# A change to a kernel

A Trainium2 kernel in raw Bass. Each change is traced through the code before it is run; then its result is given, and at the end why.

## The inputs

From the reference program:

~~~python
D_MODEL = 1024
BATCH = 1
SEQ = 256
DEPTH = 1
CTX_LEN = 256
GRID_W = 64
EPS = 1e-6
ATT_HEADS = 8
ATT_KV_HEADS = 2
ATT_GROUP = ATT_HEADS // ATT_KV_HEADS
ATT_HEAD_DIM = 64
WINDOW = 128
ATT_BLOCK = 128
ROPE_BASE = 10000.0
ROPE_AXIS_DIM = ATT_HEAD_DIM // 2
ML_HEADS = 4
ML_V_DIM = 128
ML_QK_DIM = 64
ML_CHUNK = 64
ML_CONV = 3
ATT_WIDTH = ATT_HEADS * ATT_HEAD_DIM
ATT_KV_WIDTH = ATT_KV_HEADS * ATT_HEAD_DIM
ML_WIDTH = ML_HEADS * ML_V_DIM
ML_QK_WIDTH = ML_HEADS * ML_QK_DIM
ML_GATES = 4 * ML_HEADS
MIX_WIDTH = ATT_WIDTH + ML_WIDTH
FFN_HIDDEN = -(-8 * D_MODEL // (3 * 256)) * 256
COLS = (ATT_WIDTH, ATT_KV_WIDTH, ATT_KV_WIDTH, ML_QK_WIDTH, ML_QK_WIDTH, ML_WIDTH, ML_WIDTH, ML_GATES)
IN_WIDTH = sum(COLS)
SPLIT_AT = tuple(sum(COLS[:i + 1]) for i in range(len(COLS) - 1))
CHUNK = 64
N_META = 16
WINDOW_CHUNKS = WINDOW // CHUNK
GLA_HEADS = 4
GLA_DK = 64
GLA_DV = 128
GLA_GATE_RANK = 16
GLA_GATE_TEMP = 16.0
D_FF = 2816
GLA_QK = GLA_HEADS * GLA_DK
def setup_inputs(seed=0):
    out = dict(first_inputs(seed))
    for name, value in second_inputs(seed + 1).items():
        if name != "x":
            out[name + "_2"] = value
    return out
def setup_inputs(seed=0):
    import zlib
    import numpy as np
    out = dict(_drawn_inputs(seed))
    spreads = {}
    factors = {'attn_sink': 8.0,
     'g_mlstm_out': 3.269,
     'g_post_mix': 2.784,
     'g_post_ffn': 3.209,
     'ffn1_norm_2': 6.63,
     'mix_norm_2': 4.7,
     'gla_gate_b_2': 4.784,
     'gla_out_norm_2': 24.653,
     'att_sinks_2': 64.0,
     'ffn2_norm_2': 23.16}
    for name, (base, spread) in spreads.items():
        noise = np.random.default_rng([zlib.crc32(name.encode()), seed]).standard_normal(out[name].shape)
        drawn = base * np.exp(spread * noise) if base else spread * noise
        out[name] = __import__('jax').numpy.asarray(drawn.astype(out[name].dtype))
    for name, factor in factors.items():
        out[name] = (out[name] * factor).astype(out[name].dtype)
    return out
~~~

## The kernel

This version passes the check below. Parts that the changes do not touch are left out, as marked.

~~~python
from contextlib import ExitStack
import numpy as np
import concourse.bass as bass
from concourse import mybir
F32 = mybir.dt.float32
F32R = mybir.dt.float32r
U32 = mybir.dt.uint32
ACT = mybir.ActivationFunctionType
ALU = mybir.AluOpType
ds = bass.ds
P = 128
D = 1024
KD = D // P
T = 256
L = 256
META = 16
TM = META + T
# ... lines 18 to 21 left out
HD = 64
NHEAD = 8
HALF = KH // 2
SLOT = HALF * P
RING = 4
QS = -(HD ** -0.5)
V_C, V_BADA, V_NORM, V_CONV, V_GML, V_GB, V_GO = 0, 16, 64, 128, 140, 144, 146
V_SINK1, V_SINK2, V_BG, NV = 147, 155, 163, 164
N_PRE, N_POST, N_PREF, N_POSTF, N_F1, N_MIX, N_F2, N_FIN = range(8)
PHASES = [("ada1", 4), ("win0", 1), ("win1", 1), ("win2", 1), ("win3", 1), ("win4", 1), ("ada2", 7), ("wout", 2), ("ada3", 1),
# ... lines 32 to 34 left out
COUNT = dict(PHASES)
BASE, USE = {}, {}
# ... lines 37 to 39 left out
    BASE[_name], USE[_name] = _its[_name in ADA], _use
# ... lines 41 to 46 left out
def ring_lead(g):
    name = [n for n, _ in PHASES if n not in ADA and BASE[n] <= g][-1]
    return RING_AT[name] - BASE[name]
def shape_constants():
# ... lines 51 to 79 left out
    first = [a.reshape(P, -1) for a in (perm, np.cos(ang), np.sin(ang), win, ordf, ordb, low, sel, one_row)]
# ... lines 81 to 93 left out
def program(nc, dr, out):
    with ExitStack() as root:
        def sbuf(stack, name, shape, dt=F32):
            return stack.enter_context(nc.sbuf_tensor(name, shape, dt))
        def sem(name):
            return root.enter_context(nc.semaphore(name))
# ... lines 100 to 106 left out
        R = sbuf(root, "R", [P, KD, TM])
# ... lines 108 to 112 left out
        inv = sbuf(root, "inv", [P, 512])
# ... lines 114 to 178 left out
        ffn = ExitStack()
        nH = sbuf(ffn, "nH", [P, KD, TM], F32R)
        nL = sbuf(ffn, "nL", [P, KD, TM], F32R)
# ... lines 182 to 187 stand in the diff
        hbuf = sbuf(ffn2, "hbuf", [P, 2, TM])
        ffn2.close()
        blk2 = ExitStack()
# ... lines 191 to 195 left out
        glT = sbuf(blk2, "glT", [16, TM])
        kvraw2 = sbuf(blk2, "kvraw2", [P, 2, TM])
        gkT = sbuf(blk2, "gkT", [P, 2, TM])
        gqT = sbuf(blk2, "gqT", [P, 2, T])
        gvT = sbuf(blk2, "gvT", [P, 4, TM])
        qT2 = sbuf(blk2, "qT2", [P, 4, T])
        grT = sbuf(blk2, "grT", [P, 4, T])
        gab = sbuf(blk2, "gab", [P, 2 * KD, T])
# ... lines 204 to 220 left out
        acc = root.enter_context(nc.psum_tensor("acc", [P, 4, 512], F32))
        wk = root.enter_context(nc.psum_tensor("wk", [P, 4, 512], F32))
        vec_in, tok_in, cst_in, c1_in, c2_in = (sem(n) for n in ("vec_in", "tok_in", "cst_in", "c1_in", "c2_in"))
        raw_ready = [sem(f"raw_ready{j}") for j in range(RING)]
        hi_ready, lo_ready = sem("hi_ready"), sem("lo_ready")
        mm_done = sem("mm_done")
        acc_free = [sem("acc_free0"), sem("acc_free1")]
        act_chain, dve_chain = sem("act_chain"), sem("dve_chain")
        silu_ready, mods_ready = sem("silu_ready"), sem("mods_ready")
        ada_done, ada_row, ada_cols, ada_used = sem("ada_done"), sem("ada_row"), sem("ada_cols"), sem("ada_used")
        sq5_sum = sem("sq5_sum")
        sq_ready, ssq_ps, rms_ready = sem("sq_ready"), sem("ssq_ps"), sem("rms_ready")
# ... lines 233 to 238 stand in the diff
        s_ps, s_max, p_exp, p_norm = sem("s_ps"), sem("s_max"), sem("p_exp"), sem("p_norm")
        pt_ps, pt_ready, o_ps, oh_ready, ol_ready = (sem(n) for n in ("pt_ps", "pt_ready", "o_ps", "oh_ready", "ol_ready"))
        gt_log, lf_ready, rows_ps, rows_ready = sem("gt_log"), sem("lf_ready"), sem("rows_ps"), sem("rows_ready")
        wk_arg, wk_ready = sem("wk_arg"), sem("wk_ready")
        rope_ps, rope_ready, avt_ps, avz_ready = sem("rope_ps"), sem("rope_ready"), sem("avt_ps"), sem("avz_ready")
        mvt_ps, vtok_ready, conv_ready, mqk_ready = sem("mvt_ps"), sem("vtok_ready"), sem("conv_ready"), sem("mqk_ready")
        kt_ps, ktok_ready, ks_ps, ks_ready = sem("kt_ps"), sem("ktok_ready"), sem("ks_ps"), sem("ks_ready")
        kw_ready, cst_ps, cst_ready = sem("kw_ready"), sem("cst_ps"), sem("cst_ready")
        ms_ps, mb_ps, mw_ready, z_ready, e_ready = (sem(n) for n in ("ms_ps", "mb_ps", "mw_ready", "z_ready", "e_ready"))
        a_ready, qw_ready, nd_ps, nd_used = sem("a_ready"), sem("qw_ready"), sem("nd_ps"), sem("nd_used")
        hsum_ready, hsq_ready, hss_ps, hrms = sem("hsum_ready"), sem("hsq_ready"), sem("hss_ps"), sem("hrms")
        mlo_ready, mlh_ready, mll_ready = sem("mlo_ready"), sem("mlh_ready"), sem("mll_ready")
        z_ps, z_abs, z_ln, b_ready, eb_ready = (sem(n) for n in ("z_ps", "z_abs", "z_ln", "b_ready", "eb_ready"))
        bl_ready, ed_ready, kd_ready, qk_ready = sem("bl_ready"), sem("ed_ready"), sem("kd_ready"), sem("qk_ready")
        gvt_ps, gvt_ready, kdt_ps, kdt_ready = sem("gvt_ps"), sem("gvt_ready"), sem("kdt_ps"), sem("kdt_ready")
        kv_ps, st_ready, at_ps, at_ready = sem("kv_ps"), sem("st_ready"), sem("at_ps"), sem("at_ready")
# ... lines 255 to 260 stand in the diff
        GV_BANKS = [wk[:, 2, :], wk[:, 3, :], acc[:, 2, :], acc[:, 3, :], wk[:, 2, :]]
        MV_BANKS = {2: wk[:, 0, :], 3: wk[:, 1, :], 0: wk[:, 2, :], 1: wk[:, 3, :]}
        CST_BANKS = [wk[:, 1, :], wk[:, 2, :], acc[:, 2, :], acc[:, 3, :]]
# ... lines 264 to 266 left out
        def chunk(c):
            return (0, META) if c == 0 else (META + 64 * (c - 1), META + 64 * c)
# ... lines 269 to 275 left out
        def _(sp):
# ... lines 277 to 296 left out
            def down(name, w):
                with sp.Fori(0, COUNT[name]) as i:
                    for j in range(4):
                        rows = w[SLOT * (j % 2):SLOT * (j % 2) + SLOT, ds(256 * i + P * (j // 2), P)]
                        load(name, i, j, rows.rearrange("(k p) m -> p k m", p=P))
            def gate_up(name, wg, wu, up0, behind_ada=False):
                def iteration(i):
                    for j in range(4):
                        load(name, i, j, panel(wg, 256 * i, j) if j < 2 else panel(wu, 256 * i + up0, j - 2))
                if behind_ada:
                    iteration(0)
                with sp.Fori(int(behind_ada), COUNT[name]) as i:
                    iteration(i)
# ... lines 310 to 349 left out
        def _(pool):
            pool.memset(cinq[:], 0.0)
# ... lines 352 to 358 stand in the diff
            pool.memset(avz2[:], 0.0)
            pool.memset(attm[:], 0.0).then_inc(zero2, 1)
# ... lines 361 to 366 left out
        def _(act):
# ... lines 368 to 373 left out
            def split(g, j, width, lead):
                act.wait_ge(raw_ready[j], 16 * (g + lead) + 16)
                if not (isinstance(g, int) and g == 0):
                    act.wait_ge(mm_done, 4 * g + j - 3)
                act.activation(hi[:, j, 0:width], raw[:, j, 0:width], ACT.Copy).then_inc(hi_ready, 1)
            def pipeline(name, width, evac, ahead, evac_first=False):
                first, n = BASE[name], COUNT[name]
                if n > 1:
                    with act.Fori(1, n) as i:
                        for j in range(4):
                            split(first + i, j, width, ring_lead(first))
                            evac(i - 1, j)
                for j in range(4):
                    if evac_first:
                        evac(n - 1, j)
                    if ahead:
                        split(first + n, j, ahead[j], ring_lead(first + n))
                    if not evac_first:
                        evac(n - 1, j)
            K4 = [1024] * 4
            DN = [SLOT] * 4
# ... lines 395 to 398 left out
            def multiplied(name, i, j):
                act.wait_ge(mm_done, 4 * (BASE[name] + i) + j + 1)
# ... lines 401 to 412 left out
            def norm_rms(n, width):
                act.wait_ge(ssq_ps, n + 1)
                act.activation(rms[:, 0:width], wk[:, 0, 0:width], ACT.Sqrt, bias=epsc,
                               scale=1.0 / D).then_inc(rms_ready, 1)
# ... lines 417 to 541 left out
            def square_r(k, width, t0, wait):
                act.wait_ge(*wait)
                act.activation(sq[:, k, 0:width], R[:, k, t0:t0 + width], ACT.Square).then_inc(sq_ready, 1)
            def gate_up(name, f, width, ahead):
                def evac(i, j):
                    if j == 1:
                        multiplied(name, i, j)
                        act.wait_ge(acc_free[1], USE[name] + i)
                        act.activation(sg[:, :, 0:width], acc[:, 0:2, 0:width], ACT.Silu).then_inc(acc_free[0], 1)
                    if j == 3:
                        act.wait_ge(acc_free[1], USE[name] + i + 1)
                        act.activation(gH[:, ds(2 * i, 2), 0:width], hbuf[:, :, 0:width], ACT.Copy).then_inc(gh_ready, 1)
                pipeline(name, 1024, evac, ahead)
            def normed(first, width, shift, weights=None):
                for k in range(KD):
                    if weights and k in (5, 7):
                        split(weights, (k - 1) // 2, 1024, ring_lead(weights))
                    act.wait_ge(xn_ready, first + k + 1)
                    if shift is None:
                        act.activation(nH[:, k, 0:width], sq[:, k, 0:width], ACT.Copy).then_inc(nh_ready, 1)
# ... lines 562 to 567 stand in the diff
            for k in range(KD):
                square_r(k, T, META, (r_ready, k + 1))
            for j in range(2):
                split(BASE["gu0"], j, 1024, ring_lead(BASE["gu0"]))
            norm_rms(2, T)
            ada_row2(7)
            normed(16, T, 24, BASE["gu0"])
            gate_up("gu0", 0, T, DN)
            load_sqrt(1)
# ... lines 577 to 586 stand in the diff
                        square_r(ds(2 * i + j // 2, 1), width, t0, (acc_free[j // 2], USE[name] + i + 1))
# ... lines 588 to 619 stand in the diff
            ins.then_inc(z_abs, 1)
            act.wait_ge(z_abs, 1)
            link(act.activation(tA[:], tA[:], ACT.Exp, scale=-1.0))
# ... lines 623 to 625 left out
            act.activation(avz2[0:META, 0, :, 64:128], acc[0:META, 0, 0:P].rearrange("p (g d) -> p g d", g=2), ACT.Copy)
            act.activation(avz2[:, 1:3, :, 64:128], acc[:, 0, P:3 * P].rearrange("p (t g d) -> p t g d", t=2, g=2),
                           ACT.Copy).then_inc(av2_ready, 1)
            act.wait_ge(ks2_ps, 1)
            act.activation(kS2[:], acc[:, 1, 0:TM], ACT.Copy).then_inc(ks2_ready, 1)
            for c in range(5):
                act.wait_ge(gvt_ps, c + 1)
                n = chunk(c)[1] - chunk(c)[0]
                act.activation(gvtok[0:n, c, :], GV_BANKS[c][0:n, :], ACT.Copy).then_inc(gvt_ready, 1)
            act.wait_ge(b_ready, 1)
            act.activation(tA[:], tC[:], ACT.Exp, scale=1.0 / 16)
            act.activation(tB[:], tC[:], ACT.Exp, scale=-1.0 / 16).then_inc(eb_ready, 1)
            act.wait_ge(bl_ready, 1)
            act.activation(tC[:, :, 0:208], tC[:, :, 0:208], ACT.Exp, scale=-1.0 / 16).then_inc(ed_ready, 1)
            for u in range(17):
# ... lines 641 to 644 left out
                if u >= 1:
                    n = u + 3
                    split(BASE["in2g"] + n // 4, n % 4, 1024, ring_lead(BASE["in2g"]))
                    b = UNITS[u - 1][1]
                    act.wait_ge(pt_ps, 16 + u)
                    act.activation(pT2[0:META, (u - 1) % 2, 0:P], wk[0:META, 2, 0:P], ACT.Copy)
                    act.activation(pT2[:, (u - 1) % 2, P:P * (b + 2)], wk[:, 2, P:P * (b + 2)],
# ... lines 652 to 669 stand in the diff
            grt = (tC, kdT)
            act.wait_ge(go_ps, 1)
            act.activation(og[:, 0:2, 0:T], acc[:, 0, :].rearrange("p (h t) -> p h t", h=2), ACT.Copy)
            act.activation(gsq[0][:, :, 0:T], acc[:, 0, :].rearrange("p (h t) -> p h t", h=2), ACT.Square).then_inc(go_ready, 1)
            act.wait_ge(go_ps, 2)
            act.activation(og[:, 2:4, 0:T], acc[:, 1, :].rearrange("p (h t) -> p h t", h=2), ACT.Copy).then_inc(go_cross, 1)
            act.wait_ge(go_sum, 1)
            act.activation(gsq[1][:, :, 0:T], og[:, 2:4, 0:T], ACT.Square).then_inc(go_ready, 1)
            for n in range(2):
                act.wait_ge(gss_ps, n + 1)
                act.activation(grt[n][:, :, 0:T], wk[:, 2 + n, :].rearrange("p (h t) -> p h t", h=2), ACT.Sqrt, bias=epsc,
                               scale=1.0 / P).then_inc(grms, 1)
            for n, h in enumerate(HEADS):
                act.wait_ge(yb_ready, n + 1)
                act.activation(mixH[:, 4 + h, :], og[:, n, 0:T], ACT.Copy).then_inc(ybh_ready, 1)
            pipeline("bra", 1024, nothing, K4)
            def evac_brb(i, j):
                act.wait_ge(mx_sum, j + 1)
                act.activation(nH[:, 2 * j:2 * j + 2, 0:T], gab[:, 2 * j:2 * j + 2, :], ACT.Copy).then_inc(mxh_ready, 1)
            pipeline("brb", 1024, evac_brb, K4)
            def evac_wout2(i, j):
                if j in (1, 3):
# ... lines 692 to 700 stand in the diff
        @block.vector
        def _(dve):
            chain = 0
# ... lines 704 to 708 left out
            def split(g, j, width):
                dve.wait_ge(hi_ready, 4 * g + j + 1)
                dve.tensor_tensor(lo[:, j, 0:width], raw[:, j, 0:width], hi[:, j, 0:width].bitcast(F32),
                                  ALU.subtract).then_inc(lo_ready, 1)
            def pipeline(name, width, evac, ahead, evac_first=False):
                first, n = BASE[name], COUNT[name]
                if n > 1:
                    with dve.Fori(1, n) as i:
                        for j in range(4):
                            split(first + i, j, width)
                            evac(i - 1, j)
                for j in range(4):
                    if evac_first:
                        evac(n - 1, j)
                    if ahead:
                        split(first + n, j, ahead[j])
                    if not evac_first:
                        evac(n - 1, j)
            K4 = [1024] * 4
            DN = [SLOT] * 4
# ... lines 729 to 732 left out
            def multiplied(name, i, j):
                dve.wait_ge(mm_done, 4 * (BASE[name] + i) + j + 1)
            def col(c):
                return vec[:, c:c + 1]
# ... lines 737 to 740 left out
            def norm_inv(n, width):
                dve.wait_ge(rms_ready, n + 1)
                link(dve.reciprocal(inv[:, 0:width], rms[:, 0:width]))
# ... lines 744 to 799 left out
            for n in range(4):
                src, dst = (cink[:, n], mk[:, n, :].rearrange("p (s t) -> p s t", s=2)) if n < 2 else \
# ... lines 802 to 882 left out
            for u in range(18):
# ... lines 884 to 947 left out
                if u == 16:
                    for h in range(4):
                        dve.wait_ge(mlh_ready, h + 1)
                        dve.tensor_tensor(mixL[:, 4 + h, :], hT[:, h, :], mixH[:, 4 + h, :].bitcast(F32),
                                          ALU.subtract).then_inc(mll_ready, 1)
            for j in range(4):
                split(BASE["wout"], j, 1024)
            dve.wait_ge(ada_used, 7)
# ... lines 956 to 962 stand in the diff
                        dve.scalar_tensor_tensor(out=Y[:, k, :], in0=Y[:, k, :], scalar=gmod[:, k, gain:gain + 1],
                                                 in1=inv[:, 0:T], op0=ALU.mult, op1=ALU.mult).then_inc(y_scaled, 1)
                    if k >= 1:
# ... lines 966 to 971 stand in the diff
                    dve.wait_ge(nh_ready, first + k + 1)
                    if shift is None:
                        ins = dve.tensor_tensor(nL[:, k, 0:width], sq[:, k, 0:width], nH[:, k, 0:width].bitcast(F32),
                                                ALU.subtract)
                    else:
                        ins = dve.scalar_tensor_tensor(out=nL[:, k, 0:width], in0=sq[:, k, 0:width],
                                                       scalar=mods[:, shift + k, 0:1], in1=nH[:, k, 0:width].bitcast(F32),
                                                       op0=ALU.add, op1=ALU.subtract)
                    ins.then_inc(nl_ready, 1)
                for k in range(KD):
                    if weights and k in (3, 5, 7):
                        split(weights, (k - 1) // 2, 1024)
                    dve.scalar_tensor_tensor(out=sq[:, k, 0:width], in0=R[:, k, t0:t0 + width], scalar=gain(k),
                                             in1=inv[:, 0:width], op0=ALU.mult, op1=ALU.mult).then_inc(xn_ready, 1)
                    if k >= 2:
# ... lines 987 to 992 stand in the diff
                        multiplied(name, i, j)
                        dve.wait_ge(acc_free[0], USE[name] + i + 1)
                        dve.wait_ge(lo_ready, 4 * (BASE[name] + i) + 8)
                        dve.tensor_tensor(hbuf[:, :, 0:width], sg[:, :, 0:width], acc[:, 2:4, 0:width],
                                          ALU.mult).then_inc(acc_free[1], 1)
                        dve.wait_ge(gh_ready, COUNT[name] * f + i + 1)
                        dve.tensor_tensor(gL[:, ds(2 * i, 2), 0:width], hbuf[:, :, 0:width],
                                          gH[:, ds(2 * i, 2), 0:width].bitcast(F32), ALU.subtract).then_inc(gl_ready, 1)
                pipeline(name, 1024, evac, ahead)
            def evac_half(name, width, t0):
                def evac(i, j):
                    if j in (1, 3):
                        multiplied(name, i, j)
                        k = ds(2 * i + j // 2, 1)
                        dve.scalar_tensor_tensor(out=R[:, k, t0:t0 + width], in0=acc[:, j - 1:j, 0:width], scalar=0.5,
                                                 in1=R[:, k, t0:t0 + width], op0=ALU.mult,
                                                 op1=ALU.add).then_inc(acc_free[j // 2], 1)
                return evac
            pipeline("wout", 1024, nothing, None, True)
            post_norm(1, 3)
            split(BASE["gu0"], 0, 1024)
            split_norm(2, 16, T, META, lambda k: gmod[:, k, 2:3], 24, BASE["gu0"])
            ada_columns(7)
            dve.wait_ge(ada_used, 8)
# ... lines 1017 to 1031 stand in the diff
            link(ins)
            dve.wait_ge(z_ln, 1)
            link(dve.tensor_tensor(tB[:], tB[:], tA[:], ALU.subtract))
# ... lines 1035 to 1038 left out
            dve.tensor_copy(blast[:], tC[:, :, META - 1:META + 192:64]).then_inc(b_ready, 1)
# ... lines 1040 to 1049 left out
            dve.tensor_tensor(kdT[:, :, 0:208], gkT[:, :, 0:208], tC[:, :, 0:208], ALU.mult).then_inc(kd_ready, 1)
            dve.wait_ge(kd_ready, 1)
            dve.tensor_tensor(gkT[:], gkT[:], tB[:], ALU.mult).then_inc(qk_ready, 1)
            for u in range(18):
# ... lines 1054 to 1064 left out
                                             sinkn[:, 8 + h:9 + h], ALU.add, ALU.min,
                                             negm[:, 16 + u:17 + u]).then_inc(s_max, 1)
                if u >= 2 and (u - 2) % 4 == 3:
# ... lines 1068 to 1073 stand in the diff
                    for q in range(2):
                        s = slice(64 * q, 64 * q + 64)
                        new = acc[s, c, T * t + P * q:T * t + P * q + P]
# ... lines 1077 to 1084 left out
            dve.wait_ge(zero2, 1)
            for n in range(2):
                dve.wait_ge(at_ps, n + 1)
# ... lines 1088 to 1093 stand in the diff
            for n in range(2):
                dve.wait_ge(grms, n + 1)
                link(dve.reciprocal(grt[n][:, :, 0:T], grt[n][:, :, 0:T]))
                for i in (2 * n, 2 * n + 1):
                    link(dve.scalar_tensor_tensor(out=og[:, i, 0:T], in0=og[:, i, 0:T], scalar=col(V_GO),
                                                  in1=grt[n][:, i % 2, 0:T], op0=ALU.mult, op1=ALU.mult))
                    dve.tensor_tensor(og[:, i, 0:T], og[:, i, 0:T], grT[:, HEADS[i], :], ALU.mult).then_inc(yb_ready, 1)
            for n, h in enumerate(HEADS):
                dve.wait_ge(ybh_ready, n + 1)
                dve.tensor_tensor(mixL[:, 4 + h, :], og[:, n, 0:T], mixH[:, 4 + h, :].bitcast(F32),
                                  ALU.subtract).then_inc(ybl_ready, 1)
# ... lines 1105 to 1111 left out
            def evac_brb(i, j):
# ... lines 1113 to 1115 left out
                dve.tensor_tensor(b, b, acc[:, s:s + 2, 0:T], ALU.mult).then_inc(acc_free[j % 2], 1)
                dve.wait_ge(acc_free[j % 2], USE["brb"] + j // 2 + 1)
                dve.tensor_tensor(a, a, b, ALU.add).then_inc(mx_sum, 1)
                dve.wait_ge(mxh_ready, j + 1)
                dve.tensor_tensor(nL[:, 2 * j:2 * j + 2, 0:T], a, nH[:, 2 * j:2 * j + 2, 0:T].bitcast(F32),
                                  ALU.subtract).then_inc(mxl_ready, 1)
            pipeline("bra", 1024, evac_bra, K4)
            pipeline("brb", 1024, evac_brb, K4)
            def evac_wout2(i, j):
                if j in (1, 3):
                    multiplied("wout2", i, j)
                    k = ds(4 * i + j - 1, 2)
                    dve.tensor_tensor(R[:, k, META:TM], R[:, k, META:TM], acc[:, j - 1:j + 1, 0:T],
# ... lines 1129 to 1136 stand in the diff
                dve.scalar_tensor_tensor(out=Y[:, k, :], in0=R[:, k, META:TM], scalar=col(V_NORM + KD * N_FIN + k),
                                         in1=inv[:, 0:T], op0=ALU.mult, op1=ALU.mult).then_inc(out_ready, 1)
        @block.tensor
        def _(pe):
# ... lines 1141 to 1144 left out
            def set_free(s, use):
                if not (isinstance(use, int) and use == 0):
                    pe.wait_ge(acc_free[s], use)
            def arrived(g, j):
                pe.wait_ge(lo_ready, 4 * g + j + 1)
            def pair(g, use, s, xH, xL, n, ready=None):
                set_free(s, use)
                for q in range(2):
                    half(g, s, q, xH, xL, n, ready)
# ... lines 1154 to 1165 left out
            def pairs(name, xs, n, ready=None):
                with pe.Fori(0, COUNT[name]) as i:
                    for s in range(2):
                        pair(BASE[name] + i, USE[name] + i, s, *xs, n, ready)
            def sum_squares(n, src, width, squared):
                for k in range(KD):
                    pe.wait_ge(*squared(k))
                    ins = pe.matmul(wk[:, 0, 0:width], ones, src[:, k, 0:width], start=k == 0, stop=k == KD - 1)
                ins.then_inc(ssq_ps, 1)
# ... lines 1175 to 1274 left out
            for u in range(17):
# ... lines 1276 to 1330 left out
                if u >= 1:
                    pe.wait_ge(pt_ready, u)
                    hp, b, par = UNITS[u - 1]
                    if b == 0 and par == 0 and hp >= 1:
                        pe.wait_ge(ol_ready, hp)
                    g4 = (2 * hp + par) // 4
# ... lines 1337 to 1345 stand in the diff
                        s = j // 2
                        if j % 2 == 0:
                            set_free(s, USE[name] + i)
                        arrived(BASE[name] + i, j)
                        pe.wait_ge(gl_ready, 11 * f + (6 if j % 2 == 0 else 11))
# ... lines 1351 to 1355 left out
                        ins.then_inc(mm_done, 1)
# ... lines 1357 to 1359 left out
            pairs("wout", mixed, T)
            sum_squares(1, sq, T, lambda k: (acc_free[k % 4 // 2], USE["wout"] + k // 4 + 1))
            for j in range(4):
                ada("ada3", 0, j, ADA_BANK[7], 1)
            sum_squares(2, sq, T, lambda k: (sq_ready, 8 + k + 1))
            ada_turn(7)
# ... lines 1366 to 1386 stand in the diff
                    pair(g + 1 + n, USE["in2k"] + 1 + n, s, *xs, TM if xs is allT else T)
            pe.wait_ge(c2_in, 48)
            for s in range(2):
                pe.wait_ge(acc_free[s], USE["in2g"])
            for t in range(2):
                ins = pe.matmul(wk[:, t, 0:TM], gatew[:, P * t:P * t + P], glT[:], start=True, stop=True)
# ... lines 1393 to 1397 left out
            pe.matmul(acc[:, 1, 0:TM], swap, kvraw2[:, 0, :], start=True, stop=True).then_inc(ks2_ps, 1)
# ... lines 1399 to 1444 left out
            for c in range(4):
                a, e = chunk(c)
                for t in range(2):
                    o = T * (c % 2) + P * t
# ... lines 1449 to 1454 stand in the diff
                for t in range(2):
                    ins = pe.matmul(acc[:, c, T * t:T * t + T], kdtok[0:n, c, P * t:P * t + P],
# ... lines 1457 to 1478 left out
            for n, src in enumerate((tA, tB)):
                pe.wait_ge(go_ready, n + 1)
                pe.matmul(wk[:, 2 + n, :], ones, src[:, :, 0:T], start=True, stop=True).then_inc(gss_ps, 1)
            pe.wait_ge(ol_ready, 8)
            for name, k0 in (("bra", 0), ("brb", 4)):
                if k0:
                    pe.wait_ge(ybl_ready, 4)
                for j in range(4):
                    s = j % 2
                    set_free(s, USE[name] + j // 2)
                    if name == "bra" and j == 0:
                        pe.wait_ge(grms, 2)
                    arrived(BASE[name], j)
                    for kk in range(4):
                        for m in range(2):
                            w = slice(256 * kk + P * m, 256 * kk + P * m + P)
                            ins = split_mm(acc[:, 2 * s + m, 0:T], hi[:, j, w], lo[:, j, w], mixH[:, k0 + kk, :],
# ... lines 1496 to 1503 stand in the diff
            "gla_gate_w_2", "w_branch_att_2", "w_branch_gla_2", "w_out_2", "ffn2_w_gate_2", "ffn2_w_up_2", "ffn2_w_down_2"]
def kernel(**inputs):
# ... lines 1506 to 1539 left out
~~~

## The check

Each version is built for the chip and then run in the instruction-level simulator with its race detector on. The run must end, and the outputs must be finite and agree with the reference within bounds. A version can fail by a data race, a semaphore race, a deadlock, NaN or inf, wrong values, a read of memory that it has not written, or a refusal by the build. The simulator fills memory that was never written with NaN and refuses most reads of bytes that still belong to an earlier tile. The race detector takes semaphore waits and drains, with what follows from them, as order. Queue order serves between TensorE's matmuls and transposes, except in the row-tile case below; on another engine it does not order a compute instruction's write after an earlier compute instruction's read, whatever the distance. It also counts as data races, when nothing orders them, two engines on one PSUM bank and 32-partition quadrant, reads included; two matmuls from different row tiles of one tiling mode into one bank and quadrant; and two Pool instructions in which different Q7 cores both read or both write the same 16 partitions, the cores being counted from each operand's start partition. A wait on an engine's compute instruction covers its earlier compute instructions. Most reads of SBUF or PSUM bytes last written under another tensor's name are refused, padding included.

## Change 1, to the kernel above

~~~diff
--- before.py
+++ after.py
@@ -182,6 +182,7 @@
         ffn2 = ExitStack()
         sq = sbuf(ffn2, "sq", [P, KD, TM])
         Y = sbuf(ffn2, "Y", [P, KD, T])
+        xg = sbuf(ffn2, "xg", [P, KD, TM])
         gH = sbuf(ffn2, "gH", [P, KH, TM], F32R)
         gL = sbuf(ffn2, "gL", [P, KH, TM], F32R)
         sg = sbuf(ffn2, "sg", [P, 2, TM])
@@ -233,6 +234,7 @@
         xn_ready, nh_ready, nl_ready = sem("xn_ready"), sem("nh_ready"), sem("nl_ready")
         y_scaled, r_ready = sem("y_scaled"), sem("r_ready")
         gh_ready, gl_ready = sem("gh_ready"), sem("gl_ready")
+        sg_ready, h_ready = sem("sg_ready"), sem("h_ready")
         mx_sum, mxh_ready, mxl_ready = sem("mx_sum"), sem("mxh_ready"), sem("mxl_ready")
         out_ready, out_sent = sem("out_ready"), sem("out_sent")
         pads, zero2, bias_ready = sem("pads"), sem("zero2"), sem("bias_ready")
@@ -255,6 +257,7 @@
         go_cross = sem("go_cross")
         go_ps, go_sum, go_ready, gss_ps, grms = sem("go_ps"), sem("go_sum"), sem("go_ready"), sem("gss_ps"), sem("grms")
         yb_ready, ybh_ready, ybl_ready = sem("yb_ready"), sem("ybh_ready"), sem("ybl_ready")
+        gr_ready = sem("gr_ready")
         gates_ready = sem("gates_ready")
         ks2_ps, ks2_ready, av2_ps, av2_ready = sem("ks2_ps"), sem("ks2_ready"), sem("av2_ps"), sem("av2_ready")
         epsc = EPS
@@ -352,7 +355,7 @@
             pool.memset(cink[:], 0.0).then_inc(pads, 1)
             pool.wait_ge(mm_done, 4 * BASE["win4"] + 4)
             pool.memset(avz[:], 0.0).then_inc(pads, 1)
-            pool.wait_ge(mm_done, 4 * BASE["in2k"] + 2)
+            pool.wait_ge(mm_done, 4 * BASE["in2k"] + 4)
             pool.dma_start(c2[:], dr["c2"]).then_inc(c2_in, 16)
             pool.dma_start(causal[:], dr["causal"]).then_inc(c2_in, 16)
             pool.dma_start(gatew[:], dr["gla_gate_w_2"]).then_inc(c2_in, 16)
@@ -562,6 +565,18 @@
                     else:
                         act.activation(nH[:, k, 0:width], sq[:, k, 0:width], ACT.Identity,
                                        bias=mods[:, shift + k, 0:1]).then_inc(nh_ready, 1)
+            def gate_up_scaled(name, f, width, ahead):
+                def evac(i, j):
+                    if j == 1:
+                        act.wait_ge(acc_free[0], USE[name] + i + 1)
+                        act.activation(sg[:, :, 0:width], sg[:, :, 0:width], ACT.Silu).then_inc(sg_ready, 1)
+                    if j == 3:
+                        act.wait_ge(h_ready, COUNT[name] * (f - 1) + i + 1)
+                        act.activation(gH[:, ds(2 * i, 2), 0:width], hbuf[:, :, 0:width], ACT.Copy).then_inc(gh_ready, 1)
+                pipeline(name, 1024, evac, ahead)
+            def upper(first, k, width):
+                act.wait_ge(xn_ready, first + k + 1)
+                act.activation(nH[:, k, 0:width], xg[:, k, 0:width], ACT.Copy).then_inc(nh_ready, 1)
             load_sqrt(0)
             pipeline("wout", 1024, evac_wout, None, True)
             norm_rms(1, T)
@@ -577,10 +592,10 @@
             pipeline("dn0", SLOT, evac_dn0, K4, True)
             norm_rms(3, T)
             for k in range(KD):
+                upper(24, k, TM)
                 square_r(k, TM, 0, (r_ready, 8 + k + 1))
             norm_rms(4, TM)
-            normed(24, TM, None)
-            gate_up("gu1", 1, TM, DN)
+            gate_up_scaled("gu1", 1, TM, DN)
             def evac_dn(name, width, t0):
                 def evac(i, j):
                     if j in (1, 3):
@@ -588,32 +603,15 @@
                 return evac
             load_sqrt(2)
             pipeline("dn1", SLOT, evac_dn("dn1", TM, 0), MG, True)
+            for k in range(KD):
+                upper(32, k, TM)
             norm_rms(5, TM)
-            normed(32, TM, None)
-            def evac_in2k(i, j):
-                if j not in (1, 3):
-                    return
-                s = j // 2
-                multiplied("in2k", i, j)
-                src = acc[:, 2 * s:2 * s + 2, 0:TM]
-                if i == 0 and s == 0:
-                    ins = act.activation(glT[:], acc[0:16, 0, 0:TM], ACT.Copy)
-                elif i == 0:
-                    ins = act.activation(kvraw2[:], src, ACT.Copy)
-                elif i == 1:
-                    ins = act.activation(gkT[:] if s == 0 else gqT[:], src if s == 0 else src[:, :, 0:T], ACT.Copy)
-                elif i == 2:
-                    ins = act.activation(gvT[:, 2 * s:2 * s + 2, :], src, ACT.Copy)
-                elif i == 3:
-                    ins = act.activation(qT2[:, 2 * s:2 * s + 2, :], src[:, :, 0:T], ACT.Copy, scale=QS)
-                else:
-                    ins = act.activation(grT[:, 2 * s:2 * s + 2, :], src[:, :, 0:T], ACT.Silu)
-                ins.then_inc(acc_free[s], 1)
-            first = BASE["in2k"]
             for i in range(COUNT["in2k"]):
                 for j in range(4):
-                    split(first + i + 1, j, 1024, ring_lead(first))
-                    evac_in2k(i, j)
+                    split(BASE["in2k"] + i + 1, j, 1024, ring_lead(BASE["in2k"]))
+            for s in range(2):
+                act.wait_ge(acc_free[s], USE["in2g"])
+                act.activation(grT[:, 2 * s:2 * s + 2, :], grT[:, 2 * s:2 * s + 2, :], ACT.Silu).then_inc(gr_ready, 1)
             act.wait_ge(z_ps, 1)
             for t in range(2):
                 ins = act.activation(tA[:, t, :], wk[:, t, 0:TM], ACT.Abs, bias=vec[:, V_GB + t:V_GB + t + 1])
@@ -652,18 +650,14 @@
                                    ACT.Copy).then_inc(pt_ready, 1)
                     if (u - 1) % 4 == 3:
                         heads_out(4 + (u - 1) // 4, (u - 1) // 4)
-                    if u % 2 == 0:
-                        p = u // 2 - 1
-                        multiplied("in2g", p // 2, 2 * (p % 2) + 1)
-                        act.activation(gab[:, 2 * p:2 * p + 2, :], acc[:, 2 * (p % 2):2 * (p % 2) + 2, 0:T],
-                                       ACT.Copy).then_inc(acc_free[p % 2], 1)
             act.wait_ge(kdt_ps, 1)
             act.activation(kdtok[0:META, 0, :], wk[0:META, 0, 0:T], ACT.Copy)
             act.activation(kdtok[:, 1, :], wk[0:64, 0, T:512], ACT.Copy).then_inc(kdt_ready, 1)
             act.wait_ge(kdt_ps, 2)
             act.activation(kdtok[:, 2:4, :], wk[0:64, 1, :].rearrange("p (c d) -> p c d", c=2),
                            ACT.Copy).then_inc(kdt_ready, 1)
-            act.wait_ge(acc_free[1], USE["bra"])
+            for s in range(2):
+                act.wait_ge(acc_free[s], USE["bra"])
             for n in range(2):
                 act.activation(gab[:, KD * n:KD * n + KD, :], gab[:, KD * n:KD * n + KD, :], ACT.Sigmoid).then_inc(gates_ready, 1)
             gsq = (tA, tB)
@@ -692,9 +686,10 @@
                     square_r(ds(4 * i + j - 1, 2), T, META, (acc_free[j // 2], USE["wout2"] + i + 1))
             load_sqrt(3)
             pipeline("wout2", 1024, evac_wout2, K4, True)
+            for k in range(KD):
+                upper(40, k, T)
             norm_rms(6, T)
-            normed(40, T, None)
-            gate_up("gu2", 2, T, DN)
+            gate_up_scaled("gu2", 2, T, DN)
             load_sqrt(4)
             pipeline("dn2", SLOT, evac_dn("dn2", T, META), None, True)
             norm_rms(7, T)
@@ -956,7 +951,7 @@
             dve.scalar_tensor_tensor(out=gmod[:, :, 2], in0=mods[:, 32:40, 0], scalar=1.0, in1=gains(N_PREF),
                                      op0=ALU.add, op1=ALU.mult)
             link(dve.tensor_tensor(gmod[:, :, 3], mods[:, 16:24, 0], gains(N_POST), ALU.mult))
-            def post_norm(n, gain):
+            def post_norm(n, gain, ahead=lambda k: None):
                 norm_inv(n, T)
                 for k in range(KD + 1):
                     if k < KD:
@@ -966,6 +961,7 @@
                         dve.wait_ge(y_scaled, KD * (gain - 3) + k)
                         dve.tensor_tensor(R[:, k - 1, META:TM], R[:, k - 1, META:TM], Y[:, k - 1, :],
                                           ALU.add).then_inc(r_ready, 1)
+                        ahead(k - 1)
             def split_norm(n, first, width, t0, gain, shift, weights=None):
                 norm_inv(n, width)
                 def lower(k):
@@ -987,6 +983,40 @@
                         lower(k - 2)
                 lower(KD - 2)
                 lower(KD - 1)
+            def scaled(first, k, width, t0, n):
+                dve.tensor_scalar(xg[:, k, 0:width], R[:, k, t0:t0 + width], col(V_NORM + KD * n + k), None,
+                                  ALU.mult).then_inc(xn_ready, 1)
+            def scaled_lower(first, k, width):
+                dve.wait_ge(nh_ready, first + k + 1)
+                dve.tensor_tensor(nL[:, k, 0:width], xg[:, k, 0:width], nH[:, k, 0:width].bitcast(F32),
+                                  ALU.subtract).then_inc(nl_ready, 1)
+            def split_scaled(first, width, t0, n):
+                for k in range(KD + 2):
+                    if k < KD:
+                        scaled(first, k, width, t0, n)
+                    if k >= 2:
+                        scaled_lower(first, k - 2, width)
+            def tokens_inv(width, tiles=2, rows=P):
+                return inv[0:rows, 0:width].unsqueeze(1).broadcast_to([rows, tiles, width])
+            def gate_up_scaled(name, f, width, ahead):
+                def evac(i, j):
+                    if j == 1:
+                        multiplied(name, i, j)
+                        dve.tensor_tensor(sg[:, :, 0:width], acc[:, 0:2, 0:width], tokens_inv(width),
+                                          ALU.mult).then_inc(acc_free[0], 1)
+                    if j == 3:
+                        multiplied(name, i, j)
+                        dve.wait_ge(lo_ready, 4 * (BASE[name] + i) + 8)
+                        dve.tensor_tensor(hbuf[:, :, 0:width], acc[:, 2:4, 0:width], tokens_inv(width),
+                                          ALU.mult).then_inc(acc_free[1], 1)
+                        dve.wait_ge(acc_free[1], USE[name] + i + 1)
+                        dve.wait_ge(sg_ready, COUNT[name] * (f - 1) + i + 1)
+                        dve.tensor_tensor(hbuf[:, :, 0:width], hbuf[:, :, 0:width], sg[:, :, 0:width],
+                                          ALU.mult).then_inc(h_ready, 1)
+                        dve.wait_ge(gh_ready, COUNT[name] * f + i + 1)
+                        dve.tensor_tensor(gL[:, ds(2 * i, 2), 0:width], hbuf[:, :, 0:width],
+                                          gH[:, ds(2 * i, 2), 0:width].bitcast(F32), ALU.subtract).then_inc(gl_ready, 1)
+                pipeline(name, 1024, evac, ahead)
             def gate_up(name, f, width, ahead):
                 def evac(i, j):
                     if j == 3:
@@ -1017,15 +1047,43 @@
             link(dve.tensor_tensor(gmod[:, :, 4], mods[:, 40:48, 0], gains(N_POSTF), ALU.mult))
             gate_up("gu0", 0, T, DN)
             pipeline("dn0", SLOT, nothing, K4, True)
-            post_norm(3, 4)
-            split_norm(4, 24, TM, 0, lambda k: col(V_NORM + KD * N_F1 + k), None)
-            gate_up("gu1", 1, TM, DN)
+            def next_tokens(k):
+                dve.wait_ge(r_ready, KD + k + 1)
+                scaled(24, k, TM, 0, N_F1)
+                if k >= 2:
+                    scaled_lower(24, k - 2, TM)
+            post_norm(3, 4, next_tokens)
+            scaled_lower(24, KD - 2, TM)
+            scaled_lower(24, KD - 1, TM)
+            norm_inv(4, TM)
+            gate_up_scaled("gu1", 1, TM, DN)
             pipeline("dn1", SLOT, evac_half("dn1", TM, 0), MG, True)
             dve.wait_ge(acc_free[1], USE["in2k"])
-            split_norm(5, 32, TM, 0, lambda k: col(V_NORM + KD * N_MIX + k), None)
+            split_scaled(32, TM, 0, N_MIX)
+            norm_inv(5, TM)
+            def evac_in2k(i, j):
+                if j not in (1, 3):
+                    return
+                s = j // 2
+                multiplied("in2k", i, j)
+                src = acc[:, 2 * s:2 * s + 2, :]
+                all_inv, frame_inv = tokens_inv(TM), inv[:, META:TM].unsqueeze(1).broadcast_to([P, 2, T])
+                if i == 0 and s == 0:
+                    ins = dve.tensor_tensor(glT[:], acc[0:16, 0, 0:TM], inv[0:16, 0:TM], ALU.mult)
+                elif i == 3:
+                    ins = dve.scalar_tensor_tensor(out=qT2[:, 2 * s:2 * s + 2, :], in0=src[:, :, 0:T], scalar=QS, in1=frame_inv,
+                                                   op0=ALU.mult, op1=ALU.mult)
+                else:
+                    to = {(0, 1): kvraw2, (1, 0): gkT, (1, 1): gqT, (2, 0): gvT[:, 0:2], (2, 1): gvT[:, 2:4],
+                          (4, 0): grT[:, 0:2], (4, 1): grT[:, 2:4]}[i, s]
+                    width = T if (i, s) in ((1, 1), (4, 0), (4, 1)) else TM
+                    ins = dve.tensor_tensor(to[:, :, 0:width], src[:, :, 0:width], all_inv if width == TM else frame_inv,
+                                            ALU.mult)
+                ins.then_inc(acc_free[s], 1)
             for i in range(COUNT["in2k"]):
                 for j in range(4):
                     split(BASE["in2k"] + i + 1, j, 1024)
+                    evac_in2k(i, j)
             dve.wait_ge(z_abs, 1)
             for t in range(2):
                 ins = dve.tensor_scalar(tB[:, t, :], wk[:, t, 0:TM], col(V_GB + t), 0.0, ALU.add, ALU.min)
@@ -1068,6 +1126,11 @@
                     heads_lower(4 + (u - 2) // 4, (u - 2) // 4)
                 if 1 <= u <= 16:
                     split(BASE["in2g"] + (u + 3) // 4, (u + 3) % 4, 1024)
+                if u >= 2 and u % 2 == 0 and u <= 16:
+                    p = u // 2 - 1
+                    multiplied("in2g", p // 2, 2 * (p % 2) + 1)
+                    dve.tensor_tensor(gab[:, 2 * p:2 * p + 2, :], acc[:, 2 * (p % 2):2 * (p % 2) + 2, 0:T],
+                                      inv[:, META:TM].unsqueeze(1).broadcast_to([P, 2, T]), ALU.mult).then_inc(acc_free[p % 2], 1)
             for c in range(4):
                 dve.wait_ge(kv_ps, c + 1)
                 for t in range(2):
@@ -1088,6 +1151,7 @@
                 dve.copy_predicated(attm[:, 2 * n:2 * n + 2].rearrange("p h c i -> p (h c) i"), causal[0:64],
                                     wk[0:64, n, :].rearrange("p (m i) -> p m i", m=8)).then_inc(at_ready, 1)
             grt = (tC, kdT)
+            dve.wait_ge(gr_ready, 2)
             dve.wait_ge(go_cross, 1)
             dve.tensor_tensor(og[:, 2:4, 0:T], og[:, 2:4, 0:T], acc[:, 3, :].rearrange("p (h t) -> p h t", h=2),
                               ALU.add).then_inc(go_sum, 1)
@@ -1129,8 +1193,9 @@
                                       ALU.add).then_inc(acc_free[j // 2], 1)
             pipeline("wout2", 1024, evac_wout2, K4, True)
             dve.wait_ge(acc_free[1], USE["gu2"])
-            split_norm(6, 40, T, META, lambda k: col(V_NORM + KD * N_F2 + k), None)
-            gate_up("gu2", 2, T, DN)
+            split_scaled(40, T, META, N_F2)
+            norm_inv(6, T)
+            gate_up_scaled("gu2", 2, T, DN)
             pipeline("dn2", SLOT, evac_half("dn2", T, META), None, True)
             norm_inv(7, T)
             for k in range(KD):
@@ -1337,9 +1402,15 @@
                     vs = slice(64, 192) if par == 0 else slice(0, P)
                     transposed_out(par, b, [(avz[:, t, g4, vs], pT[:, (u - 1) % 2, P * t:P * t + P])
                                                    for t in range(4)])
-            def gate_up(name, first, t0, width):
+            def gate_up(name, first, t0, width, sums=None):
                 xs = (lambda k: nH[:, k, t0:t0 + width], lambda k: nL[:, k, t0:t0 + width])
-                pairs(name, xs, width, (nl_ready, first, 1))
+                if sums:
+                    pair(BASE[name], USE[name], 0, *xs, width, (nl_ready, first, 1))
+                    sums()
+                    pair(BASE[name], USE[name], 1, *xs, width)
+                with pe.Fori(1 if sums else 0, COUNT[name]) as i:
+                    for s in range(2):
+                        pair(BASE[name] + i, USE[name] + i, s, *xs, width, None if sums else (nl_ready, first, 1))
             def down(name, f, width):
                 with pe.Fori(0, COUNT[name]) as i:
                     for j in range(4):
@@ -1366,21 +1437,20 @@
             gate_up("gu0", 16, 0, T)
             down("dn0", 0, T)
             sum_squares(3, sq, T, lambda k: (acc_free[k % 2], USE["dn0"] + k // 2 + 1))
-            sum_squares(4, sq, TM, lambda k: (sq_ready, 16 + k + 1))
-            gate_up("gu1", 24, 0, TM)
+            gate_up("gu1", 24, 0, TM, lambda: sum_squares(4, sq, TM, lambda k: (sq_ready, 16 + k + 1)))
             down("dn1", 1, TM)
-            sum_squares(5, sq, TM, lambda k: (sq_ready, 24 + k + 1))
             allT = (lambda k: nH[:, k, :], lambda k: nL[:, k, :])
             frames = (lambda k: nH[:, k, META:TM], lambda k: nL[:, k, META:TM])
             g = BASE["in2k"]
             set_free(0, USE["in2k"])
             for q in range(2):
                 arrived(g, q)
-                pe.wait_ge(nl_ready, 32 + 4 * (q + 1))
                 for kk in range(4):
                     k, w = 4 * q + kk, slice(16 * kk, 16 * kk + 16)
+                    pe.wait_ge(nl_ready, 32 + k + 1)
                     ins = split_mm(acc[0:16, 0, 0:TM], hi[:, q, w], lo[:, q, w], nH[:, k, :], nL[:, k, :], k == 0, k == KD - 1)
                 ins.then_inc(mm_done, 1)
+            sum_squares(5, sq, TM, lambda k: (sq_ready, 24 + k + 1))
             pair(g, USE["in2k"], 1, *allT, TM)
             for n, (a, b) in enumerate(((allT, frames), (allT, allT), (frames, frames), (frames, frames))):
                 for s, xs in enumerate((a, b)):
@@ -1449,6 +1519,8 @@
                     ins = pe.transpose(wk[0:e - a, c // 2, o:o + P], kdT[:, t, a:e], ident)
                 if c % 2:
                     ins.then_inc(kdt_ps, 1)
+            for s in range(2):
+                pe.wait_ge(acc_free[s], USE["bra"])
             for c in range(4):
                 n = chunk(c)[1] - chunk(c)[0]
                 pe.wait_ge(kdt_ready, c // 2 + 1)
@@ -1496,8 +1568,7 @@
                                            mixL[:, k0 + kk, :], kk == 0, kk == 3)
                     ins.then_inc(mm_done, 1)
             pairs("wout2", (lambda k: nH[:, k, 0:T], lambda k: nL[:, k, 0:T]), T, (mxl_ready, 0, 0.5))
-            sum_squares(6, sq, T, lambda k: (sq_ready, 32 + k // 2 + 1))
-            gate_up("gu2", 40, 0, T)
+            gate_up("gu2", 40, 0, T, lambda: sum_squares(6, sq, T, lambda k: (sq_ready, 32 + k // 2 + 1)))
             down("dn2", 2, T)
             sum_squares(7, sq, T, lambda k: (sq_ready, 36 + k + 1))
 _WEIGHTS = ["w_ada", "w_in", "w_out", "w_ffn_in", "w_ffn_out", "ffn1_w_gate_2", "ffn1_w_up_2", "ffn1_w_down_2", "w_in_2",
~~~

### Trace

1. Hunks in order.
 - `xg` [P, KD, TM] added in `ffn2`; `gH`, `gL`, `sg`, `hbuf` move up.
 - Semaphores `sg_ready`, `h_ready`, `gr_ready`.
 - Pool waits `mm_done` 4·in2k+4 instead of +2 before the c2/causal/gatew DMAs.
 - ACT: `gate_up_scaled`, `upper`; norms 4, 5, 6 replaced; in2k evacuation removed; `grT` Silu in place; in2g `gab` evacuation removed; both `acc_free` awaited before the sigmoids.
 - DVE: `ahead` in `post_norm`; `scaled`, `scaled_lower`, `tokens_inv`, `gate_up_scaled`; in2k and `gab` evacuations scaled by `inv`; a `gr_ready` wait.
 - PE: `sums` inside `gate_up`; `sum_squares(5)` after in2k's first half; waits for `acc_free` at `USE["bra"]` before the kv matmuls.

2. Space. `xg` costs 8·272·4 = 8704 bytes per partition. Root and parts of the stacks are left out, so a total cannot be formed.

3. Operands. `tensor_scalar(xg, R, col, None, ALU.mult)` is SBUF with a [P,1] scalar. `acc[:, 0:2, 0:width]` times `tokens_inv(width)` has one PSUM input and one SBUF input, which the Trainium skill's PSUM page permits (at most one tensor from PSUM). Shapes are [128,2,272] throughout. `glT` is [16,272] against `inv[0:16, 0:TM]`. gkT, kvraw2 and gvT take 272; gqT, grT and qT2 take 256 with `inv[:, META:TM]`, matching PE's `allT`/`frames` order. All legal.

4. Norm 4 hand-over. At post_norm k=1 the add makes `r_ready` 9; `next_tokens(0)` waits KD+0+1 = 9, ordering the read of R after its same-engine write. `scaled(24,0)` makes `xn_ready` 25; ACT `upper(24,0)` waits 25, gives `nh_ready` 25, then `square_r(0)` waits `r_ready` 9. At k=3, `next_tokens(2)` runs `scaled_lower(24,0)` on `nh_ready` 25. The last two lowers use 31 and 32. ACT never waits for something DVE issues behind a wait on ACT. No cycle.

5. Does `norm_inv(4)` overwrite `inv` while post_norm(3) still reads it? The last trip waits `y_scaled` at KD·1+8 = 16, which covers all eight scalings. Closed.

6. PE in gu1: `pair(..., 0)` needs splits j=0,1, done as dn0's K4 ahead, and `nl_ready` 25..32. Then `sum_squares(4)` waits `sq_ready` 17..24, which ACT issues before `norm_rms(4)`. It writes wk bank 0, last read by `norm_rms(3)`, an earlier ACT instruction than those squares. Pair 1 without `ready` follows on the same queue after pair 0's waits, and the Fori starts at 1. No other work is needed for `ssq_ps` to reach 5, so ACT and DVE are released.

7. gu1 evacuation, i=0. j=1: DVE reads acc 0:2, writes `sg`, `acc_free[0]` = USE+1; ACT waits that and does Silu, `sg_ready` 1. j=3: DVE writes `hbuf`, waits its own `acc_free[1]` USE+1 and `sg_ready` 1, multiplies, `h_ready` 1; ACT copies to gH, `gh_ready` 11+1; DVE writes gL. For gu2, f=2: `sg_ready` and `h_ready` start at 11+1. Counts agree. PE frees come once per half, as before.

8. Is `hbuf` at i+1 written while gL's subtract at i still reads it on DVE? `wait_ge(lo_ready, 4*(BASE+i)+8)` names the split issued just before, which comes after that subtract, and a wait covers earlier instructions. For the last trip the DN split is ahead of evac, so the value is reached. `sg` at i+1 follows its read by `h_ready` → ACT → `gh_ready` → DVE. Closed.

9. `inv` rewritten by `norm_inv(5)`: its gu1 readers incremented `acc_free`; DVE's own wait on `acc_free[1]` at `USE["in2k"]` covers them. `norm_inv(6)` likewise follows `acc_free[1]` at `USE["gu2"]`, after the gab reads. Whether an omitted DVE line uses `inv` as scratch between in2k and u=16 is not printed.

10. xg reuse. `scaled(32,k)` follows the lowers of 24 through `nl_ready` → PE → `mm_done` → DVE. For 40, xg lies on blk2 bytes; all printed blk2 users precede wout2, and DVE waits `USE["gu2"]`. Each read of xg is over exactly the width written under that name (TM, TM, T). No stale name.

11. in2k and aliasing. PE runs half 0 with `nl_ready` 33..40, then `sum_squares(5)` on `sq_ready` 25..32 from dn1's ACT squares. Could DVE's `glT` write land on sq or xg still being read? DVE is past `norm_inv(5)`, which follows `rms_ready` and hence `ssq_ps` 6; ACT's xg reads are behind `nh_ready`, DVE's own behind `nl_ready` → PE → `mm_done`. Pool's DMAs: half 0 gives 4g+2 before the sums of squares, so +2 would not protect sq; +4 is pair s=1, issued after them, and TensorE matmuls complete in order. Closed by the changed constant.

12. in2k loop: DVE splits (i+1, j), then evacuates at j=1,3. ACT's split of (1,0) waits mm_done 4·in2k+1, given by PE without any evacuation. At i=4 j=3 the split is in2g's. PE's next use of acc 0:2 waits the evacuation just issued. No cycle. `gkT` and `gqT` are now both written and read on DVE: before those reads DVE waits `z_abs`, which follows ACT's `z_ps`, which follows PE's waits on both `acc_free` at `USE["in2g"]`. So the writes are complete.

13. `grT` Silu waits `acc_free[s]` at `USE["in2g"]`, gives `gr_ready` 2; DVE waits 2 before `yb`. Silu comes after scaling, so the value is right. The Abs/Exp bias is added after `glT` is scaled, also right.

14. in2g. u=2: p=0, `multiplied("in2g",0,1)`; u=10: p=4, (2,1); u=16: p=7, (3,3). The evac follows DVE's split n=u+3, so PE's lo data run ahead. Lines 1399-1444 with PE's halves are left out; ACT waited the same counts at the same u, and the printed `heads_lower` that serves PE's `ol_ready` at u=4hp+1 precedes the evac in that u. No cycle appears in what is printed.

15. The removed ACT evac ordered the kv matmuls through `kdt_ready`. It is replaced by PE's `acc_free[s]` at `USE["bra"]` for both sets, and ACT's sigmoids wait both. From gu1 on, all printed `acc_free` increments are DVE's, so no wait has two sources. Closed.

16. gu2: `nl_ready` 41..48, `sq_ready` 33..36 by k//2, `ssq_ps` 7. ACT's `upper(40)` precedes `norm_rms(6)`; DVE's `norm_inv(6)` comes after its lowers. Numerically, per-token scaling commutes with the contraction, and the hi/lo split is relative.

17. No fault found. The riskiest access is the in2k evacuation writing blk2 bytes where sq and xg lay; `norm_inv(5)` and `nl_ready` → `mm_done` close it. Remaining doubt: the space total, hidden uses of `inv`, and PE's hidden order in the u loop. The forecast is a pass.

Verdict before the run: it passes the check (chance of passing: 79 in 100).

### Result

The version passed the check.

## Why change 1 passed

A near version failed with a data race:

~~~text
PsumBankConflict: PSUM bank conflict (core 0): PE WRITE(acc) and the earlier DVE READ(acc) both use PSUM bank 2, partitions 0-31, and nothing orders them: the earlier instruction is DVE instruction #773 and engine PE is only synchronized with DVE instructions through #771.
Prior Instruction I-3234 : DVE TensorTensor wait:S[mm_done]>=184 out=[dt.float32@gab_set+3584:[[4096, 128], [1, 512]]] in=[dt.float32@acc_set+1024:[[2048, 128], [512, 2], [1, 256]], dt.float32@inv_set+16:[[512, 128], [0, 2], [1, 256]]] op=AluOpType.mult  update:S[acc_free1]++1
[cut]
~~~

From that version to this one:

~~~diff
--- before.py
+++ after.py
@@ -1520,4 +1520,6 @@
                 if c % 2:
                     ins.then_inc(kdt_ps, 1)
+            for s in range(2):
+                pe.wait_ge(acc_free[s], USE["bra"])
             for c in range(4):
                 n = chunk(c)[1] - chunk(c)[0]
~~~

The change moves the `gab` evacuation from ACT to DVE, and that is where it could most easily have broken. Before, ACT read `acc` and later issued the `kdtok` copies. PE's `pe.wait_ge(kdt_ready, c // 2 + 1)` before the kv matmuls therefore also covered those reads. Once DVE does the reading, `kdt_ready` says nothing about its last evacuation.

The passing version adds, just before the kv loop, `pe.wait_ge(acc_free[s], USE["bra"])` for both `s`. DVE's last evacuation ends in `.then_inc(acc_free[p % 2], 1)`, so the matmul into `acc[:, c, ...]` comes after the read.

The near version differs only by those two lines. Its message names the DVE multiply that waits `mm_done` >= 184, writes `gab` at element 3584 = 14·256, and reads `acc` from element 1024, which is bank 2. That is p = 7 at u = 16, reading `acc[:, 2:4]`. Its increment goes to `acc_free1`, the count that the missing wait would have required.

The PE write into bank 2 is likely the kv matmul of c = 2; the message does not print it. PE was synchronized only through DVE #771, and the read is #773. The rule is in the check and the message: two engines on one bank and quadrant with no order. The Trainium skill's PSUM page says such an overlap raises `PSUM_COLLISION` on the chip. That is not run here.

The trace in hindsight. The forecast was right. Step 15 decided it: it found both the order lost through `kdt_ready` and PE's replacement wait, which the near run confirms. Step 17 instead ranked the in2k evacuation as riskiest.

Step 14 is false in "precedes the evac in that u": DVE's second loop runs `heads_lower` at u = 5, 9, 13, 17, while the evacuation needs even u, 2 to 16. The printed PE wait on `ol_ready` there also stands beside `avz`, `pT`, not the second loop's `pT2`. Step 3 is false in "[128,2,272] throughout": gu2 passes `T`, so its tiles are [128,2,256].

Step 4 is false in "ACT never waits for something DVE issues behind a wait on ACT": ACT's `upper(24, 3)` waits for `scaled(24, 3)`, which DVE issues after `scaled_lower(24, 0)` has waited on ACT's `nh_ready` 25. The awaited ACT instruction is an earlier one, so there is still no cycle.

Step 14 also rested on left-out PE lines, and step 9 left `inv` open. The pass settles space, `inv` and the loop's order for the simulator.

To carry over. When a PSUM evacuation moves to another engine, check every later matmul into those banks for a wait that covers the new reader, since a semaphore from the old engine may no longer order it.
